# A change to a kernel

A Trainium2 kernel in raw Bass. Each change is traced through the code before it is run; then its result is given, and at the end why.

## The inputs

From the reference program:

~~~python
D_MODEL = 2048
BATCH = 1
SEQ = 256
DEPTH = 1
GRID_W = 64
CTX_LEN = 256
N_MIXERS = 3
N_MOD = 6
MLP_HIDDEN = 4 * D_MODEL
NORM_EPS = 1e-6
FNET_GROUPS = 8
FNET_GROUP_DIM = D_MODEL // FNET_GROUPS
HGRN_EXPAND = 128
HGRN_HEADS = D_MODEL // HGRN_EXPAND
HGRN_DK = HGRN_EXPAND
HGRN_DV = D_MODEL // HGRN_HEADS
HGRN_F = HGRN_HEADS * HGRN_DK
HGRN_CHUNK = 16
DIFF_HEAD_DIM = 128
DIFF_HEADS = D_MODEL // (2 * DIFF_HEAD_DIM)
DIFF_V_DIM = 2 * DIFF_HEAD_DIM
Q_BLOCK = 128
ROPE_BASE = 10000.0
F32 = jnp.float32
CHUNK = 64
HEAD_DIM = 128
N_HEADS_SB = 8
N_HEADS_FOX = 8
W_SB = N_HEADS_SB * HEAD_DIM
W_FOX = N_HEADS_FOX * HEAD_DIM
MIX_WIDTH = W_SB + W_FOX
IN_COLS = 3 * W_SB + 3 * W_FOX + N_HEADS_FOX
D_FF = 4 * D_MODEL
EPS = 1e-6
_drawn_inputs = setup_inputs
def setup_inputs(seed=0):
    out = dict(first_inputs(seed))
    for name, value in second_inputs(seed + 1).items():
        if name != "x":
            out[name + "_2"] = value
    return out
def setup_inputs(seed=0):
    import zlib
    import numpy as np
    out = dict(_drawn_inputs(seed))
    spreads = {}
    factors = {'b_mod': 3.573}
    for name, (base, spread) in spreads.items():
        noise = np.random.default_rng([zlib.crc32(name.encode()), seed]).standard_normal(out[name].shape)
        drawn = base * np.exp(spread * noise) if base else spread * noise
        out[name] = __import__('jax').numpy.asarray(drawn.astype(out[name].dtype))
    for name, factor in factors.items():
        out[name] = (out[name] * factor).astype(out[name].dtype)
    return out
~~~

## The kernel

This version passes the check below. Parts that the changes do not touch are left out, as marked.

~~~python
from collections import defaultdict
from contextlib import ExitStack, contextmanager
import numpy as np
import concourse.bass as bass
from concourse import mybir
P = 128
SEQ = 256
D = 2048
TT = SEQ // P
KT = D // P
CW = 512
NC = D // CW
HALVES = KT // 2
LEAD = 4
RAW = 4
QUARTERS = 4
HD = 128
HEADS = 8
# ... lines 19 to 29 left out
FNET_AFTER = range(2, 14)
SEQ_AHEAD = 5
GATE_ROWS = 10
# ... lines 33 to 39 stand in the diff
LAST_SLOTS = {0: (("z", 0),), 1: (("z", 1),), 2: (("mid", 0),), 3: (("z", 2), ("mid", 1), ("out", 0)),
              5: (("z", 3), ("mid", 2), ("out", 1)), 7: (("mid", 3), ("out", 2)), 8: (("out", 3),),
              10: (("turn", 0), ("turn", 1))}
# ... lines 43 to 45 left out
class Tally:
# ... lines 47 to 49 left out
    def at(self, name, d=0):
        v = self.c[name] + d
        per = self.per.get(name, 0)
        return v if self.q is None or per == 0 else self.q * per + (v - self.start * per)
    def add(self, name, k=1):
        self.c[name] += k
    def arrived(self):
        v = 16 * (self.c["raw"] // RAW + 1)
        per = 16 * (self.per.get("raw", 0) // RAW)
        return v if self.q is None or per == 0 else self.q * per + (v - self.start * per)
    @contextmanager
    def loop(self, eng, start, stop, **per):
        before = dict(self.c)
        with eng.Fori(start, stop) as q:
            self.q, self.start, self.per = q, start, per
            yield q
        self.q, self.start, self.per = None, 0, {}
        for name in set(self.c) | set(per):
            one = self.c[name] - before.get(name, 0)
            assert one == per.get(name, 0), (name, one)
            self.c[name] = before.get(name, 0) + one * (stop - start)
# ... lines 71 to 73 left out
def program(nc, x, c_in, w_mod, b_mod, norm_g, w_mlp_in, w_mlp_out, fnet_w, g_attn, w_in, b_f,
# ... lines 75 to 81 left out
    with ctx:
        def sb(name, shape, dtype=f32):
            return ctx.enter_context(nc.sbuf_tensor(name, shape, dtype))
        def sem(name):
            return ctx.enter_context(nc.semaphore(name))
        raw = sb("raw", [P, RAW, 4 * CW])
        w_high = sb("w_high", [P, LEAD, 2 * CW], f32r)
        w_low = sb("w_low", [P, LEAD, 2 * CW], f32r)
        h_both = sb("h_both", [P, KT, 2, SEQ], f32r)
        u_high = sb("u_high", [P, KT, SEQ], f32r)
        u_low = sb("u_low", [P, KT, SEQ], f32r)
        xs = sb("xs", [P, TT, D])
        acc = sb("acc", [P, TT, D])
        grow = sb("grow", [P, D])
        scr = sb("scr", [P, 2 * D])
# ... lines 97 to 113 left out
        rstd_2 = sb("rstd_2", [P, TT])
# ... lines 115 to 127 left out
        ps = ctx.enter_context(nc.psum_tensor("ps", [P, 8, CW], f32))
        def lin(n):
# ... lines 130 to 135 stand in the diff
        def mod_acc(v):
            return scr[:, 0:D] if v in (1, 3) else scr[:, D:2 * D]
        def seq_dft(g):
            g %= SEQ_AHEAD
            if g < 2:
# ... lines 141 to 148 stand in the diff
        kT = acc[:, 1, :].rearrange("p (b h s) -> p b h s", b=2, h=GH)
        vv = grow[:, :].rearrange("p (b t n) -> p b t n", b=2, t=TT)
        stage = scr[:, 0:TT * CW].rearrange("p (t n) -> p t n", t=TT)
        heads = scr[:, TT * CW:2 * TT * CW].rearrange("p (t n) -> p t n", t=TT)
        normed = scr[:, 2 * TT * CW:3 * TT * CW].rearrange("p (t n) -> p t n", t=TT)
        sel = scr[0:HEADS, 3 * TT * CW:4 * TT * CW].rearrange("p (h n) -> p h n", h=HEADS)
        zs = extra[:, 0:768].rearrange("p (b n) -> p b n", b=2)
        ew = extra[:, 768:1536].rearrange("p (b n) -> p b n", b=2)
        negc = sb("negc", [HEADS, SEQ])
# ... lines 158 to 169 left out
        mod_cols = sem("mod_cols")
# ... lines 171 to 174 left out
        seq_done, seq_taken = sem("seq_done"), sem("seq_taken")
        scaled, dft_done = sem("scaled"), sem("dft_done")
# ... lines 177 to 183 stand in the diff
        gated = sem("gated")
        x_updated = sem("x_updated")
# ... lines 186 to 202 left out
        def _(eng):
            t = Tally()
            def load(src, shape=None):
                slot = t.c["raw"] % RAW
                if t.c["raw"] >= RAW or t.q is not None:
                    eng.wait_ge(raw_used, t.at("raw", 1 - RAW))
                dst = raw[:, slot, :]
                if shape is not None:
                    dst = dst.rearrange("p (k n) -> p k n", k=4)
                eng.dma_start(dst, src).then_inc(raw_loaded[slot], 16)
# ... lines 213 to 237 left out
            def mlp_chunk(w1, w2, q, ch):
                step, j = divmod(ch, 4)
# ... lines 240 to 277 left out
            for part in range(2):
                piece = slice(part * D // 2, (part + 1) * D // 2)
                for tt, ready in ((1, final_second), (0, final_first)):
                    eng.wait_ge(ready, part + 1)
                    eng.dma_start(outv[:, tt, piece], acc[:, tt, piece]).then_inc(out_done, 16)
# ... lines 283 to 307 left out
            eng.wait_ge(o_ready, GROUPS * GH)
            eng.dma_start(grow[:, :], g_final.broadcast_to([P, D])).then_inc(grow_in, 16)
# ... lines 310 to 316 stand in the diff
                    eng.wait_ge(low_first, t.at("chunk", 0))
                else:
                    t.add("raw")
                    eng.wait_ge(raw_used, t.at("raw", 0))
                for tt in range(TT):
                    for kk in range(2):
                        k = 2 * hh + kk
                        wh = w_high[:, slot, kk * CW:(kk + 1) * CW]
# ... lines 325 to 337 stand in the diff
                    eng.wait_ge(low_first, t.at("chunk", 0))
                else:
# ... lines 340 to 355 stand in the diff
                if place:
                    eng.wait_ge(mod_cols, t.c["mod_cols"])
                for j in range(KT):
                    last = eng.matmul(ps[:, 3, place * KT + j:place * KT + j + 1],
                                      mod_acc(v)[:, j * P:(j + 1) * P], ones[:, 0:1], start=True, stop=True)
                last.then_inc(mod_read, 1)
                t.add("mod_cols")
            def sum_scale_2_by_quarters():
                for part in range(4):
# ... lines 365 to 368 left out
                    for j in range(4 * part, 4 * part + 4):
                        last = eng.matmul(ps[:, TURN_BANKS[4 + part], j:j + 1],
                                          mod_acc(4)[:, j * P:(j + 1) * P], ones[:, 0:1], start=True, stop=True)
                    last.then_inc(part_read if part < 3 else mod_read, 1)
                t.add("mod_cols")
            def sum_partitions_to_rows(v):
# ... lines 375 to 377 left out
                t.add("mod_cols")
            def turn(dst, src):
                for b in range(4):
                    last = eng.transpose(dst[:, b * P:(b + 1) * P], src[:, b * P:(b + 1) * P], ident)
                return last
            def norm_turn(first, stop):
                for i in range(first, stop):
# ... lines 385 to 387 left out
                    turn(ps[:, TURN_BANKS[i], :], acc[:, tt, j * CW:(j + 1) * CW]).then_inc(n_posed, 1)
            def plain_turn(first, stop):
                for i in range(first, stop):
                    j, tt = divmod(i, TT)
                    t.add("norm")
                    if t.c["norm"] > TT * NC + 4:
                        eng.wait_ge(n_scaled, t.c["norm"] - 4)
                    turn(side(i % 4), xs[:, tt, j * CW:(j + 1) * CW]).then_inc(n_posed, 1)
            def h_ready(hh):
                if hh % 2 == 0:
                    eng.wait_ge(n_low, t.c["stage"] + 2 + hh)
            def mlp(start, stop, mods=()):
                def mod_passed(chunk):
                    if t.c["half"] % 2 == 0 and chunk - 2 in mods:
# ... lines 402 to 409 stand in the diff
                            if c == 0:
                                h_ready(hh)
                            half_up(c, hh)
# ... lines 413 to 427 stand in the diff
            eng.transpose(side(0)[:, 0:V_ALL], junk[0:V_ALL, 0:P], cst[0:V_ALL, C_ID:C_ID + V_ALL])\
               .then_inc(vec_turned, 1)
# ... lines 430 to 432 left out
            def over_sequence(g):
                for d in range(2):
                    k = 2 * g + d
                    for tt in range(TT):
                        last = eng.matmul(side(2 * (g % 2) + d), acc[:, tt, k * P:(k + 1) * P],
                                          tables[:, tt, 0:2 * SEQ], start=(tt == 0), stop=(tt == 1))
# ... lines 439 to 447 left out
            for g in range(FG):
# ... lines 449 to 453 left out
                for e in range(2):
                    dst = lin(g)[:, 0, e * SEQ:(e + 1) * SEQ]
                    for d in range(2):
                        eng.matmul(dst, tables[:, d, e * P:(e + 1) * P], seq_dft(g)[:, d, 0:SEQ],
                                   start=(d == 0), stop=False)
                        last = eng.matmul(dst, tables[:, d, 2 * SEQ + e * P:2 * SEQ + (e + 1) * P],
                                          seq_dft(g)[:, d, SEQ:2 * SEQ], start=False, stop=(d == 1))
                last.then_inc(dft_done, 1)
            eng.wait_ge(dft_low, FG)
            t.add("raw", GATE_AHEAD)
            for c in range(NC):
# ... lines 465 to 471 stand in the diff
                    if hh % 2 and ch == GATE_ROWS:
                        sum_partitions_to_rows(2)
                t.add("summed")
            t.add("raw", KT - SHIFT_AT)
            eng.wait_ge(raw_used, t.c["raw"])
            eng.wait_ge(summed, NC)
            sum_partitions_to_columns(3, 2)
            norm_turn(0, 4)
            eng.wait_ge(mod_cols, 4)
            t.add("raw", KT)
            sum_scale_2_by_quarters()
            for i in range(4, 8):
                if i < 7:
                    eng.wait_ge(part_cols, i - 3)
                else:
                    eng.wait_ge(mod_cols, 5)
# ... lines 488 to 493 stand in the diff
                for i in range(first, stop):
                    eng.wait_ge(x_updated, TT * NC + i + 1)
                    plain_turn(i, i + 1)
            turn_updated(0, 4)
            def forget_logits():
                eng.wait_ge(f_low, 1)
                for k in range(KT):
                    piece = slice(k * HEADS, (k + 1) * HEADS)
                    both = h_both[:, k, :, :].rearrange("p e s -> p (e s)")
                    eng.matmul(side(2)[0:HEADS, :], wf_high[:, piece], both, start=(k == 0), stop=False)
                    last = eng.matmul(side(2)[0:HEADS, 0:SEQ], wf_low[:, piece], h_high[:, k, :],
# ... lines 505 to 512 left out
            def forget_sums():
# ... lines 514 to 516 left out
                eng.matmul(side(3)[0:HEADS, 0:SEQ], lf[0], cst[:, C_LE:C_LE + SEQ], start=True, stop=False)
                eng.matmul(side(3)[0:HEADS, P:SEQ], lf[1], le, start=False, stop=True)
                col = side(3)[:, SEQ:SEQ + 2 * HEADS]
# ... lines 520 to 587 left out
            def turn_qk(n, tt):
                g, r = divmod(n, 3)
                done = 4 * g + 2 * r + tt
                if tt == 0:
                    eng.wait_ge(qkv_taken, n + 1)
                if done:
                    eng.wait_ge(a_turned, done)
                if r == 0 and tt == 0 and g >= 2:
                    eng.wait_ge(m_scaled, 2 * (g - 1))
                turn(side(0), stage[:, tt, :]).then_inc(a_posed, 1)
            for n in range(3 * GROUPS):
                if n < 2:
                    eng.wait_ge(summed, t.c["summed"] - 1 + n)
                else:
                    eng.wait_ge(qkv_taken, n - 1)
                g, r = divmod(n, 3)
# ... lines 604 to 610 stand in the diff
                        turn_qk(n - 1, hh // 2)
                    if n == 0 and hh == 7:
                        forget_logits()
# ... lines 614 to 617 left out
                    if g:
                        attention(g - 1, SLOTS.get(r * HALVES + hh, ()))
            for y, (c, j) in enumerate([o for o in OUT_ORDER for _ in range(2)]):
                hh = 2 * j + y % 2
                if hh == 0:
                    if c < 2:
                        eng.wait_ge(qkv_taken, 3 * GROUPS - 1 + c)
                    else:
# ... lines 626 to 632 stand in the diff
                if y in PLAIN_TURNS:
                    j = PLAIN_TURNS[y]
                    eng.wait_ge(summed, t.c["summed"] - (y == 15))
# ... lines 636 to 639 left out
            eng.wait_ge(summed, t.c["summed"])
            plain_turn(TT * (NC - 1), TT * NC)
            t.add("stage", TT * NC)
            mlp(0, QUARTERS)
        @block.scalar
        def _(eng):
            t = Tally()
            def link(ins):
                ins.then_inc(act_link, 1)
                t.add("link")
                eng.wait_ge(act_link, t.at("link", 0))
            def high_part():
                h = t.c["high"]
# ... lines 653 to 655 left out
                if h >= LEAD or t.q is not None:
                    eng.wait_ge(half_used, t.at("high", 1 - LEAD))
                eng.activation(w_high[:, h % LEAD, :], raw[:, slot, (h % 2) * 2 * CW:(h % 2 + 1) * 2 * CW],
                               ACT.Copy).then_inc(high_ready, 1)
                t.add("high")
                if h % 2:
                    t.add("raw")
            def square_sum(src, column):
                if t.c["squared"] or t.q is not None:
                    eng.wait_ge(squared, t.at("squared", 0))
# ... lines 666 to 668 left out
            def step_squares(target, c, done):
                eng.wait_ge(summed, done)
# ... lines 671 to 679 left out
            def scale_turned(i, scale, shift):
# ... lines 681 to 685 left out
                for b in range(4):
                    k = 4 * j + b
                    bank = TURN_BANKS[i] if shift is not None else 4 + i % 4
                    src, dst = ps[:, bank, b * P:(b + 1) * P], turned[:, i % 2, b * P:(b + 1) * P]
                    if shift is None:
                        last = eng.activation(dst, src, ACT.Copy, scale=scale[:, k:k + 1])
                    else:
                        last = eng.activation(dst, src, ACT.Identity, scale=scale[:, k:k + 1],
                                              bias=shift[:, k:k + 1])
                last.then_inc(n_scaled, 1)
# ... lines 696 to 699 left out
            def mlp_body(target, mods=(), ahead=True):
                for y in range(64):
                    if y < 60 or ahead:
                        high_part()
                        if t.c["high"] % 2 == 0 and (y // 2) in mods:
                            t.add("raw")
                    c, hh = divmod(y, HALVES)
                    if hh == 7:
# ... lines 708 to 723 stand in the diff
            eng.dma_start(ident, consts[:, C_ID:C_ID + P]).then_inc(vec_in, 16)
            for src, row, rows in ((c_in, V_C, KT), (norm_g[0:1, :], V_G0, KT), (norm_g[2:3, :], V_G2, KT),
# ... lines 726 to 730 left out
            eng.dma_start(xs[:, :, :], x.rearrange("(t p) n -> p t n", p=P)).then_inc(x_in, 16)
# ... lines 732 to 736 left out
            for i in range(TT * NC):
                tt, j = divmod(i, NC)
                square_sum(xs[:, tt, j * CW:(j + 1) * CW], i)
            root()
            eng.wait_ge(rstd_ready, 1)
            for tt in range(TT):
                eng.activation(acc[:, tt, :], xs[:, tt, :], ACT.Copy, scale=rstd[:, tt:tt + 1])\
                   .then_inc(yn_ready, 1)
            for g in range(SEQ_AHEAD):
                eng.wait_ge(seq_done, g + 1 if g < SEQ_AHEAD - 1 else g + 2)
                for d in range(2):
                    last = eng.activation(seq_dft(g)[:, d, :], side(2 * (g % 2) + d), ACT.Copy)
                last.then_inc(seq_taken, 1)
            eng.wait_ge(seq_taken, SEQ_AHEAD)
            eng.wait_ge(mod_cols, 2)
            def scale_and_shift(g):
# ... lines 753 to 755 left out
                for d in range(2):
                    k = 2 * g + d
                    dst = seq_dft(g)[:, d, :]
# ... lines 759 to 767 left out
            for g in range(FG):
# ... lines 769 to 771 left out
                eng.activation(h_high[:, 2 * g:2 * g + 2, :],
                               lin(g)[:, 0, :].rearrange("p (e s) -> p e s", e=2), ACT.Copy).then_inc(dft_high, 1)
            t.add("raw", 2 * KT + GATE_AHEAD)
            def fnet_high():
                high_part()
                if t.c["high"] % 2 == 0 and t.c["high"] // 2 - 1 in FNET_AFTER:
# ... lines 778 to 780 left out
            for y in range(NC * HALVES):
                if y < NC * HALVES - LEAD:
                    fnet_high()
                if y % HALVES == 7:
                    t.add("done", 8)
                    t.add("summed")
                    step_squares(acc, y // HALVES, t.c["summed"])
# ... lines 788 to 791 left out
            eng.wait_ge(mod_cols, 4)
            for i in range(TT * NC):
                if i % 2 == 0:
                    eng.wait_ge(part_cols, i // 2 + 1) if i < 6 else eng.wait_ge(mod_cols, 5)
# ... lines 796 to 802 stand in the diff
                mlp_body(acc)
            root()
            for i in range(TT * NC):
                scale_turned(i, cols[:, V_GA:V_GA + KT], None)
            def take_qkv(n):
                g, r = divmod(n, 3)
                t.add("done", 8)
                eng.wait_ge(half_used, t.c["done"])
                if r < 2:
# ... lines 812 to 815 left out
                    dst, scale = stage, rstd_q if r == 0 else rstd
                else:
                    if g >= 2:
                        eng.wait_ge(o_ready, GH * (g - 1))
                    dst, scale = vv[:, g % 2, :, :], rstd
                for tt in range(TT):
                    last = eng.activation(dst[:, tt, :], lin(n)[:, tt, :], ACT.Copy, scale=scale[:, tt:tt + 1])
                last.then_inc(qkv_taken, 1)
            def forget_high():
                eng.wait_ge(f_raw, 48)
                eng.activation(wf_high[:, :], wf[:, :], ACT.Copy).then_inc(f_high, 1)
# ... lines 827 to 847 left out
            def take_middle(g, i):
# ... lines 849 to 855 left out
                else:
                    eng.wait_ge(mid_ready, n + 1)
                    eng.activation(probs[:, n % 2, :], side(2)[:, 0:384], ACT.Copy).then_inc(probs_ready, 1)
# ... lines 859 to 875 left out
            for n in range(3 * GROUPS):
                g, r = divmod(n, 3)
                for hh in range(HALVES):
# ... lines 879 to 890 left out
                    if g:
                        attention(g - 1, SLOTS.get(r * HALVES + hh, ()))
            for y, (c, j) in enumerate([o for o in OUT_ORDER for _ in range(2)]):
                high_part()
                if j == 3 and y % 2:
                    t.add("summed")
                    step_squares(xs, c, t.c["summed"])
# ... lines 898 to 900 left out
                        scale_turned(TT * PLAIN_TURNS[y] + tt, cols[:, V_GM:V_GM + KT], None)
            t.add("done", 8 * NC)
# ... lines 903 to 909 stand in the diff
            root()
            eng.wait_ge(rstd_ready, t.c["root"])
            eng.wait_ge(final_gained, NC)
            for part in range(2):
                piece = acc[:, 0, part * D // 2:(part + 1) * D // 2]
                eng.activation(piece, piece, ACT.Copy, scale=rstd[:, 0:1]).then_inc(final_first, 1)
        @block.vector
        def _(eng):
            t = Tally()
            def link(ins):
                ins.then_inc(vec_link, 1)
                t.add("link")
                eng.wait_ge(vec_link, t.at("link", 0))
            def low_part():
                h = t.c["low"]
                slot = t.c["raw"] % RAW
                piece = slice((h % 2) * 2 * CW, (h % 2 + 1) * 2 * CW)
                eng.wait_ge(high_ready, t.at("low", 1))
                eng.tensor_tensor(w_low[:, h % LEAD, :], raw[:, slot, piece], w_high[:, h % LEAD, :].bitcast(f32),
                                  ALU.subtract).then_inc(raw_used if h % 2 else low_first, 1)
                t.add("low")
                if h % 2:
                    t.add("raw")
            def mod_tile(v, kk):
                slot = t.c["raw"] % RAW
                eng.wait_ge(raw_loaded[slot], t.arrived())
                if t.c["raw"]:
                    eng.wait_ge(raw_used, t.at("raw", 0))
                eng.scalar_tensor_tensor(out=mod_acc(v), in0=raw[:, slot, :], scalar=silu_c[:, bass.ds(kk, 1)],
                                         in1=mod_acc(v), op0=ALU.mult, op1=ALU.add).then_inc(raw_used, 1)
                t.add("raw")
            def mod_columns(v, place):
# ... lines 942 to 944 left out
                if place == 0:
                    link(eng.tensor_copy(col, src))
                    eng.tensor_scalar(shift1[:, :], col, float(SEQ), None, ALU.mult).then_inc(mod_cols, 1)
                elif place == 2:
                    eng.tensor_copy(col, src).then_inc(mod_cols, 1)
                else:
                    eng.scalar_tensor_tensor(out=scale1[:, :], in0=src, scalar=1.0, in1=cols[:, V_G0:V_G0 + KT],
                                             op0=ALU.add, op1=ALU.mult).then_inc(mod_cols, 1)
            def mod_rows(v, loads):
                eng.wait_ge(mod_read, v + 1)
                eng.wait_ge(grow_in, 16 * loads)
                for j in range(NC):
                    piece = grow[:, j * CW:(j + 1) * CW]
                    ins = eng.tensor_tensor(piece, side(j), piece, ALU.mult)
                return ins
            def mean_square():
# ... lines 961 to 963 left out
                eng.tensor_scalar(ms[:, :], ms[:, :], 1.0 / D, EPS, ALU.mult, ALU.add).then_inc(ms_ready, 1)
# ... lines 965 to 968 left out
            def gate(c, dst=None):
                if dst is None:
                    eng.wait_ge(squared, t.c["squared"])
                else:
                    eng.wait_ge(summed, t.c["summed"])
                piece = acc[:, :, c * CW:(c + 1) * CW]
                row = grow[:, c * CW:(c + 1) * CW].unsqueeze(1).to_broadcast([P, TT, CW])
                eng.tensor_tensor(piece if dst is None else dst, piece, row, ALU.mult).then_inc(gated, 1)
                t.add("gated")
            def update(i, last=None):
                j, tt = divmod(i, TT)
                src = acc[:, tt, j * CW:(j + 1) * CW] if last is None or j < NC - 1 else last[:, tt, :]
                piece = xs[:, tt, j * CW:(j + 1) * CW]
                if i == 0:
                    eng.wait_ge(gated, t.c["gated"])
                eng.scalar_tensor_tensor(out=piece, in0=src, scalar=rstd[:, tt:tt + 1],
                                         in1=piece, op0=ALU.mult, op1=ALU.add).then_inc(x_updated, 1)
                t.add("squared")
                t.add("updated")
            def normalize(i):
                j, tt = divmod(i, TT)
                piece = slice(j * CW, (j + 1) * CW)
                if i == 0 and t.c["updated"]:
                    eng.wait_ge(x_updated, t.c["updated"])
                eng.tensor_scalar(acc[:, tt, piece], xs[:, tt, piece], rstd[:, tt:tt + 1], None, ALU.mult)\
                   .then_inc(xn_ready, 1)
            def split_h(i):
# ... lines 996 to 998 left out
                high = h_high[:, 4 * j:4 * j + 4, tt * P:(tt + 1) * P]
                eng.wait_ge(n_scaled, t.c["norm"])
                eng.tensor_copy(high, src).then_inc(n_high, 1)
# ... lines 1002 to 1021 stand in the diff
                t.add("squared", TT)
            def gain(c):
                eng.wait_ge(summed, t.at("summed", 0))
                row = grow[:, c * CW:(c + 1) * CW].unsqueeze(1).to_broadcast([P, TT, CW])
                eng.tensor_tensor(acc[:, :, c * CW:(c + 1) * CW], xs[:, :, c * CW:(c + 1) * CW], row, ALU.mult)\
                   .then_inc(final_gained, 1)
            def mlp_body(target, q=0, mods=(), ahead=True, after=None, last=None, step=add_step):
                for y in range(64):
# ... lines 1030 to 1036 stand in the diff
                        low_part()
# ... lines 1038 to 1049 stand in the diff
            eng.tensor_copy(cols[:, :], side(0)[:, 0:V_ALL]).then_inc(vec_ready, 1)
            eng.wait_ge(silu_exp, 1)
            eng.wait_ge(vec_ready, 1)
            link(eng.tensor_scalar(silu_t[:, KT:2 * KT], silu_t[:, 0:KT], 1.0, None, ALU.add))
            link(eng.reciprocal(silu_t[:, 0:KT], silu_t[:, KT:2 * KT]))
            link(eng.tensor_tensor(silu_c[:, :], silu_t[:, 0:KT], cols[:, V_C:V_C + KT], ALU.mult))
# ... lines 1056 to 1062 left out
            with t.loop(eng, 2, KT // RAW, raw=RAW) as q:
# ... lines 1064 to 1070 left out
            with t.loop(eng, 2, KT // RAW, raw=RAW) as q:
# ... lines 1072 to 1074 left out
            for i in range(GATE_AHEAD):
# ... lines 1076 to 1079 left out
                if g >= 0:
                    eng.wait_ge(dft_high, g + 1)
                    eng.tensor_tensor(h_low[:, 2 * g:2 * g + 2, :],
                                      lin(g)[:, 0, :].rearrange("p (e s) -> p e s", e=2),
                                      h_high[:, 2 * g:2 * g + 2, :].bitcast(f32), ALU.subtract).then_inc(dft_low, 1)
# ... lines 1085 to 1093 left out
            for y in range(-LEAD, NC * HALVES):
                if y < NC * HALVES - LEAD:
                    low_part()
                    ch = t.c["low"] // 2 - 1
                    if t.c["low"] % 2 == 0 and ch in FNET_AFTER:
                        next_tile()
                elif y < NC * HALVES - 1:
                    next_tile()
                if y < 0:
                    continue
# ... lines 1104 to 1110 stand in the diff
                elif y == 2 * GATE_ROWS + 5:
                    gate(0)
                elif y == 2 * GATE_ROWS + 7:
                    gate(1)
            def last_scale_tile():
# ... lines 1116 to 1118 left out
                for part in range(4):
                    piece = slice(part * CW, (part + 1) * CW)
                    sums = mod_acc(4)[:, piece]
                    eng.scalar_tensor_tensor(out=sums, in0=raw[:, slot, piece], scalar=silu_c[:, KT - 1:KT],
                                             in1=sums, op0=ALU.mult, op1=ALU.add)\
# ... lines 1124 to 1127 left out
            for i in range(left):
# ... lines 1129 to 1131 left out
                elif i == 1:
                    gate(NC - 1)
                    mean_square()
                elif i == 2:
                    invert()
                elif 3 <= i < 11:
# ... lines 1138 to 1147 left out
            for part in range(4):
                piece = slice(part * KT // 4, (part + 1) * KT // 4)
                eng.wait_ge(part_read, part + 1) if part < 3 else eng.wait_ge(mod_read, 5)
                eng.scalar_tensor_tensor(out=scale2[:, piece], in0=ps[:, TURN_BANKS[4 + part], piece], scalar=1.0,
                                         in1=cols[:, V_G2:V_G2 + KT][:, piece], op0=ALU.add, op1=ALU.mult)\
                   .then_inc(part_cols if part < 3 else mod_cols, 1)
# ... lines 1154 to 1159 left out
            with t.loop(eng, 0, MOD_LOOPS, low=64, raw=32 + len(MOD_AFTER), t=NC, done=64, squared=TT * NC,
                        summed=NC) as q:
                mlp_body(acc, q, MOD_AFTER)
            mod_rows(5, 2).then_inc(mod_cols, 1)
            for q in range(MOD_LOOPS, QUARTERS - 1):
                mlp_body(acc)
            eng.wait_ge(mod_cols, 6)
# ... lines 1167 to 1193 left out
            def forget_gate():
                eng.wait_ge(f_exp, 1)
                eng.scalar_tensor_tensor(out=fl[:, :], in0=fl[:, :], scalar=0.0, in1=fe[:, :],
                                         op0=ALU.min, op1=ALU.subtract).then_inc(f_ready, 1)
            def forget_sums():
                eng.wait_ge(c_sum, 1)
                eng.tensor_scalar(negc[:, :], side(3)[0:HEADS, 0:SEQ], -1.0, None, ALU.mult)
                eng.tensor_copy(csum[:, :], side(3)[:, SEQ:SEQ + TT * HEADS]).then_inc(c_ready, 1)
            def turned_qk(n, tt):
# ... lines 1203 to 1205 left out
                dst = (qT, kT)[r][:, g % 2, :, tt * P:(tt + 1) * P]
                eng.tensor_copy(dst, side(0).rearrange("p (h n) -> p h n", h=GH)).then_inc(a_turned, 1)
# ... lines 1208 to 1242 left out
            def take_out(g, i):
# ... lines 1244 to 1265 left out
                if i == GH - 1:
                    flat = normed.rearrange("p t (h n) -> p (t h) n", n=HD)
                    src = heads.rearrange("p t (h n) -> p (t h) n", n=HD)
                    eng.tensor_scalar(hms[:, :], hms[:, :], 1.0 / HD, EPS, ALU.mult, ALU.add).then_inc(hms_ready, 1)
# ... lines 1270 to 1273 left out
            def take_mixed(g, tt):
                src = fin[:, :].rearrange("p (b n) -> p b n", b=4)
                high = u_high[:, 4 * g:4 * g + 4, tt * P:(tt + 1) * P]
                eng.wait_ge(m_scaled, 2 * g + tt + 1)
                eng.tensor_copy(high, src).then_inc(m_high, 1)
                eng.wait_ge(m_high, 2 * g + tt + 1)
                eng.tensor_tensor(u_low[:, 4 * g:4 * g + 4, tt * P:(tt + 1) * P], src, high.bitcast(f32),
                                  ALU.subtract).then_inc(m_low, 1)
# ... lines 1282 to 1288 left out
            for n in range(3 * GROUPS):
                g, r = divmod(n, 3)
                for hh in range(HALVES):
# ... lines 1292 to 1294 left out
                    if n == 0 and hh == 5:
                        mean_square()
                        invert()
                        eng.tensor_scalar(rstd_q[:, :], rstd[:, :], float(HD) ** -0.5, None, ALU.mult)\
# ... lines 1299 to 1307 left out
                    if g:
                        attention(g - 1, SLOTS.get(r * HALVES + hh, ()))
            t.add("done", 8 * 3 * GROUPS)
            done = t.c["done"]
# ... lines 1312 to 1318 stand in the diff
                    for tt in range(TT):
                        split_h(TT * PLAIN_TURNS[y] + tt)
# ... lines 1321 to 1324 left out
            link(eng.tensor_tensor(rstd_2[:, :], rstd[:, :], rstd[:, :], ALU.mult))
            with t.loop(eng, 0, QUARTERS - 1, low=64, raw=32, t=NC, done=64, squared=TT * NC, summed=NC) as q:
                mlp_body(xs, step=add_scaled_step)
            eng.wait_ge(grow_in, 48)
            mlp_body(xs, ahead=False, after=gain, last=lambda: gain(NC - 1), step=add_scaled_step)
# ... lines 1330 to 1332 left out
            for part in range(2):
                piece = acc[:, 1, part * D // 2:(part + 1) * D // 2]
                eng.tensor_scalar(piece, piece, rstd[:, 1:2], None, ALU.mult).then_inc(final_second, 1)
def shape_constants():
# ... lines 1337 to 1343 left out
    n = np.arange(SEQ)
    angle = 2.0 * np.pi * ((n[:, None] * n[None, :]) % SEQ) / SEQ
# ... lines 1346 to 1372 left out
~~~

## The check

Each version is built for the chip and then run in the instruction-level simulator with its race detector on. The run must end, and the outputs must be finite and agree with the reference within bounds. A version can fail by a data race, a semaphore race, a deadlock, NaN or inf, wrong values, a read of memory that it has not written, or a refusal by the build. The simulator fills memory that was never written with NaN and refuses most reads of bytes that still belong to an earlier tile. The race detector takes semaphore waits and drains, with what follows from them, as order. Queue order serves between TensorE's matmuls and transposes, except in the row-tile case below; on another engine it does not order a compute instruction's write after an earlier compute instruction's read, whatever the distance. It also counts as data races, when nothing orders them, two engines on one PSUM bank and 32-partition quadrant, reads included; two matmuls from different row tiles of one tiling mode into one bank and quadrant; and two Pool instructions in which different Q7 cores both read or both write the same 16 partitions, the cores being counted from each operand's start partition. A wait on an engine's compute instruction covers its earlier compute instructions. Most reads of SBUF or PSUM bytes last written under another tensor's name are refused, padding included.

## Change 1, to the kernel above

~~~diff
--- before.py
+++ after.py
@@ -33,7 +33,7 @@
 SHIFT_AT = GATE_AHEAD + len(FNET_AFTER) - KT
 MOD_AFTER = (2, 5, 8, 11, 14, 18, 22, 26)
 MOD_LOOPS = KT // len(MOD_AFTER)
-TURN_BANKS = (0, 1, 4, 5, 6, 7, 2, 3)
+TURN_BANKS = (4, 5, 6, 7, 0, 1, 2, 3)
 SLOTS = {5: (("z", 0),), 7: (("z", 1), ("mid", 0)), 10: (("z", 2), ("mid", 1), ("out", 0)),
          13: (("z", 3), ("mid", 2), ("out", 1)), 15: (("mid", 3), ("out", 2)), 18: (("out", 3),),
          21: (("turn", 0),), 23: (("turn", 1),)}
@@ -130,6 +130,11 @@
             return ps[:, 2 * (n % 2):2 * (n % 2) + 2, :]
         def side(b):
             return ps[:, 4 + b, :]
+        def grown(c):
+            return ps[:, 4 - 4 * (c % 2):8 - 4 * (c % 2), :]
+        def shrunk(c):
+            first = (4, 6, 0, 2)[c]
+            return ps[:, first:first + 2, :]
         ident = cst[:, C_ID:C_ID + P]
         ones = cst[:, C_ONE:C_ONE + P]
         h_high, h_low = h_both[:, :, 0, :], h_both[:, :, 1, :]
@@ -141,8 +146,8 @@
                 return grow[:, g * D // 2:(g + 1) * D // 2].rearrange("p (d n) -> p d n", d=2)
             return acc[:, :, (g - 2) * CW:(g - 1) * CW]
         gated_last = scr[:, 0:TT * CW].rearrange("p (t n) -> p t n", t=TT)
-        relu = scr[:, 0:TT * CW].rearrange("p (t n) -> p t n", t=TT)
-        hidden = scr[:, TT * CW:2 * TT * CW].rearrange("p (t n) -> p t n", t=TT)
+        z_low = scr[:, 0:4 * SEQ].rearrange("p (b n) -> p b n", b=4)
+        hidden = scr[:, 4 * SEQ:8 * SEQ].rearrange("p (b n) -> p b n", b=4)
         tables = extra[:, :].rearrange("p (t n) -> p t n", t=2)
         turned = extra[:, 0:2 * CW].rearrange("p (b n) -> p b n", b=2)
         qT = acc[:, 0, :].rearrange("p (b h s) -> p b h s", b=2, h=GH)
@@ -177,7 +182,7 @@
         dft_high, dft_low = sem("dft_high"), sem("dft_low")
         acc_zero = sem("acc_zero")
         summed = sem("summed")
-        up_taken, up_ready = sem("up_taken"), sem("up_ready")
+        up_half, up_taken, up_ready = sem("up_half"), sem("up_taken"), sem("up_ready")
         t_high, t_low = sem("t_high"), sem("t_low")
         xn_ready, n_posed = sem("xn_ready"), sem("n_posed")
         n_scaled, n_high, n_low = sem("n_scaled"), sem("n_high"), sem("n_low")
@@ -310,7 +315,7 @@
         @block.tensor
         def _(eng):
             t = Tally()
-            def half(n, hh, high, low):
+            def half(out, hh, high, low):
                 slot = t.c["half"] % LEAD
                 if t.c["half"] % 2 == 0:
                     t.add("chunk")
@@ -325,13 +330,13 @@
                         wl = w_low[:, slot, kk * CW:(kk + 1) * CW]
                         ah = high[:, k, tt * P:(tt + 1) * P]
                         al = low[:, k, tt * P:(tt + 1) * P]
-                        dst = lin(n)[:, tt, :]
+                        dst = out[:, tt, :]
                         eng.matmul(dst, ah, wh, start=(k == 0), stop=False)
                         eng.matmul(dst, ah, wl, start=False, stop=False)
                         last = eng.matmul(dst, al, wh, start=False, stop=(k == KT - 1))
                 last.then_inc(half_used, 1)
                 t.add("half")
-            def half_up(n, hh):
+            def half_up(c, hh):
                 slot = t.c["half"] % LEAD
                 if t.c["half"] % 2 == 0:
                     t.add("chunk")
@@ -340,16 +345,13 @@
                     t.add("raw")
                     eng.wait_ge(raw_used, t.at("raw", 0))
                 for b in range(4):
-                    dst = lin(n)[:, b // 2, (b % 2) * SEQ:(b % 2 + 1) * SEQ]
+                    dst = grown(c)[:, b, :]
                     for kk in range(2):
                         k = 2 * hh + kk
                         wh = w_high[:, slot, kk * CW + b * P:kk * CW + (b + 1) * P]
                         wl = w_low[:, slot, kk * CW + b * P:kk * CW + (b + 1) * P]
-                        eng.matmul(dst, wh, h_high[:, k, :], start=(k == 0 and b % 2 == 0), stop=False,
-                                   skip_group_check=True)
-                        eng.matmul(dst, wh, h_low[:, k, :], start=False, stop=False, skip_group_check=True)
-                        last = eng.matmul(dst, wl, h_high[:, k, :], start=False, stop=(k == KT - 1),
-                                          skip_group_check=True)
+                        eng.matmul(dst, wh, h_both[:, k, :, :].rearrange("p e s -> p (e s)"), start=(k == 0), stop=False)
+                        last = eng.matmul(dst[:, 0:SEQ], wl, h_high[:, k, :], start=False, stop=(k == KT - 1))
                 last.then_inc(half_used, 1)
                 t.add("half")
             def sum_partitions_to_columns(v, place):
@@ -402,8 +404,11 @@
                         t.add("raw")
                 with t.loop(eng, start, stop, half=64, chunk=32, raw=32 + len(mods), summed=NC, up=NC, t=NC):
                     for c in range(NC):
-                        if c < 2:
-                            eng.wait_ge(summed, t.at("summed", c - 1))
+                        if c == 0:
+                            eng.wait_ge(n_scaled, t.c["stage"] + (TT * NC if t.c["stage"] else 4))
+                            eng.wait_ge(summed, t.at("summed", -2))
+                        elif c == 1:
+                            eng.wait_ge(summed, t.at("summed", 0))
                         else:
                             eng.wait_ge(up_taken, t.at("up", -1))
                         for hh in range(HALVES):
@@ -413,15 +418,13 @@
                             mod_passed(4 * c + hh // 2)
                         t.add("up")
                     for c in range(NC):
-                        if c < 2:
-                            eng.wait_ge(up_taken, t.at("up", c - 1))
-                        else:
-                            eng.wait_ge(summed, t.at("summed", -1))
+                        if c % 2 == 0:
+                            eng.wait_ge(up_taken, t.at("up", -1 if c == 0 else 0))
                         for hh in range(HALVES):
                             if c == 0 and hh % 2 == 0:
                                 t.add("t")
                                 eng.wait_ge(t_low, t.at("t", 0))
-                            half(c, hh, u_high, u_low)
+                            half(shrunk(c), hh, u_high, u_low)
                             mod_passed(4 * (NC + c) + hh // 2)
                         t.add("summed")
             eng.wait_ge(vec_in, 16 * 8)
@@ -465,7 +468,7 @@
                 if c >= 2:
                     eng.wait_ge(summed, c - 1)
                 for hh in range(HALVES):
-                    half(c, hh, h_high, h_low)
+                    half(lin(c), hh, h_high, h_low)
                     ch = 4 * c + hh // 2
                     if hh % 2 and ch in FNET_AFTER:
                         t.add("raw")
@@ -488,6 +491,7 @@
                 norm_turn(i, i + 1)
             mlp(0, MOD_LOOPS, MOD_AFTER)
             sum_partitions_to_rows(5)
+            eng.wait_ge(mod_cols, 6)
             mlp(MOD_LOOPS, QUARTERS)
             t.add("stage", TT * NC)
             def turn_updated(first, stop):
@@ -604,7 +608,7 @@
                 for hh in range(HALVES):
                     if n == 0:
                         h_ready(hh)
-                    half(n, hh, h_high, h_low)
+                    half(lin(n), hh, h_high, h_low)
                     if n == 0 and hh < 2:
                         turn_updated(2 * hh + 4, 2 * hh + 6)
                     if hh in (1, 3) and n % 3:
@@ -626,7 +630,7 @@
                         eng.wait_ge(summed, t.c["summed"] - 1)
                 if y % 2 == 0 and (y < 6 or j == 3):
                     eng.wait_ge(m_low, 2 * (j + 1))
-                half(c, hh, u_high, u_low)
+                half(lin(c), hh, u_high, u_low)
                 if hh == 7:
                     t.add("summed")
                 attention(GROUPS - 1, LAST_SLOTS.get(y, ()))
@@ -708,16 +712,10 @@
                         t.add("done", 8)
                         eng.wait_ge(half_used, t.at("done", 0))
                         if c < NC:
-                            t.add("up")
-                            eng.activation(relu, lin(c), ACT.Relu).then_inc(up_taken, 1)
-                            eng.wait_ge(up_taken, t.at("up", 0))
-                            if t.q is not None or t.c["t"]:
-                                eng.wait_ge(t_low, t.at("t", 0))
                             t.add("t")
-                            eng.activation(hidden, relu, ACT.Square).then_inc(up_ready, 1)
+                            eng.activation(z_low, grown(c)[:, :, SEQ:2 * SEQ], ACT.Copy).then_inc(up_half, 1)
                             eng.wait_ge(up_ready, t.at("t", 0))
-                            eng.activation(u_high[:, 4 * c:4 * c + 4, :], hidden.rearrange("p t (b n) -> p (t b) n", b=2),
-                                           ACT.Copy).then_inc(t_high, 1)
+                            eng.activation(u_high[:, 4 * c:4 * c + 4, :], hidden, ACT.Copy).then_inc(t_high, 1)
                         else:
                             t.add("summed")
                             step_squares(target, c - NC, t.at("summed", 0))
@@ -796,7 +794,7 @@
                 scale_turned(i, scale2, mcol[:, 2 * KT:3 * KT])
                 if i % 2:
                     high_part()
-            with t.loop(eng, 0, MOD_LOOPS, high=64, raw=32 + len(MOD_AFTER), t=NC, done=64, up=NC, summed=NC,
+            with t.loop(eng, 0, MOD_LOOPS, high=64, raw=32 + len(MOD_AFTER), t=NC, done=64, summed=NC,
                         squared=TT * NC):
                 mlp_body(acc, MOD_AFTER)
             for q in range(MOD_LOOPS, QUARTERS):
@@ -903,7 +901,7 @@
             for tt in range(TT):
                 scale_turned(TT * (NC - 1) + tt, cols[:, V_GM:V_GM + KT], None)
             root()
-            with t.loop(eng, 0, QUARTERS - 1, high=64, raw=32, t=NC, done=64, up=NC, summed=NC,
+            with t.loop(eng, 0, QUARTERS - 1, high=64, raw=32, t=NC, done=64, summed=NC,
                         squared=TT * NC):
                 mlp_body(xs)
             mlp_body(xs, ahead=False)
@@ -1002,20 +1000,20 @@
                 eng.wait_ge(n_high, t.c["norm"])
                 eng.tensor_tensor(h_low[:, 4 * j:4 * j + 4, tt * P:(tt + 1) * P], src, high.bitcast(f32),
                                   ALU.subtract).then_inc(n_low, 1)
-            def add_step(target, n, c):
+            def add_step(target, out, c):
                 eng.wait_ge(half_used, t.at("done", 0))
                 piece = (acc if target is None else target)[:, :, c * CW:(c + 1) * CW]
                 if target is None:
-                    eng.tensor_copy(piece, lin(n)).then_inc(summed, 1)
-                else:
-                    eng.tensor_tensor(piece, lin(n), piece, ALU.add).then_inc(summed, 1)
+                    eng.tensor_copy(piece, out).then_inc(summed, 1)
+                else:
+                    eng.tensor_tensor(piece, out, piece, ALU.add).then_inc(summed, 1)
                 t.add("summed")
                 t.add("squared", TT)
-            def add_scaled_step(target, n, c):
+            def add_scaled_step(target, out, c):
                 eng.wait_ge(half_used, t.at("done", 0))
                 for tt in range(TT):
                     piece = target[:, tt, c * CW:(c + 1) * CW]
-                    last = eng.scalar_tensor_tensor(out=piece, in0=lin(n)[:, tt, :], scalar=rstd_2[:, tt:tt + 1],
+                    last = eng.scalar_tensor_tensor(out=piece, in0=out[:, tt, :], scalar=rstd_2[:, tt:tt + 1],
                                                     in1=piece, op0=ALU.mult, op1=ALU.add)
                 last.then_inc(summed, 1)
                 t.add("summed")
@@ -1030,7 +1028,7 @@
                     if y % HALVES == 7:
                         t.add("done", 8)
                         if y // HALVES >= NC:
-                            step(target, y // HALVES, y // HALVES - NC)
+                            step(target, shrunk(y // HALVES - NC), y // HALVES - NC)
                     if y == 63 and last is not None:
                         last()
                     if y < 60 or ahead:
@@ -1038,12 +1036,17 @@
                         if t.c["low"] % 2 == 0 and (y // 2) in mods:
                             mod_tile(5, q * len(mods) + mods.index(y // 2))
                     c, hh = divmod(y, HALVES)
+                    if 1 <= c <= NC and hh == 0:
+                        t.add("t")
+                        eng.wait_ge(up_half, t.at("t", 0))
+                        eng.tensor_tensor(z_low, grown(c - 1)[:, :, 0:SEQ], z_low, ALU.add).then_inc(up_taken, 1)
+                        eng.wait_ge(up_taken, t.at("t", 0))
+                        eng.scalar_tensor_tensor(out=hidden, in0=z_low, scalar=0.0, in1=z_low, op0=ALU.max,
+                                                 op1=ALU.mult).then_inc(up_ready, 1)
                     if 1 <= c <= NC and hh == 1:
-                        t.add("t")
                         eng.wait_ge(t_high, t.at("t", 0))
                         piece = slice(4 * (c - 1), 4 * c)
-                        eng.tensor_tensor(u_low[:, piece, :], hidden.rearrange("p t (b n) -> p (t b) n", b=2),
-                                          u_high[:, piece, :].bitcast(f32), ALU.subtract).then_inc(t_low, 1)
+                        eng.tensor_tensor(u_low[:, piece, :], hidden, u_high[:, piece, :].bitcast(f32), ALU.subtract).then_inc(t_low, 1)
                     if after is not None and hh == 1 and c > NC:
                         after(c - 1 - NC)
             eng.wait_ge(vec_turned, 1)
@@ -1104,7 +1107,7 @@
                 c, hh = divmod(y, HALVES)
                 if hh == 7:
                     t.add("done", 8)
-                    add_step(None, c, c)
+                    add_step(None, lin(c), c)
                 if y == 2 * GATE_ROWS + 3:
                     mod_rows(2, 1).then_inc(mod_cols, 1)
                     eng.wait_ge(mod_cols, 3)
@@ -1312,7 +1315,7 @@
             for y, (c, j) in enumerate([o for o in OUT_ORDER for _ in range(2)]):
                 if j == 3 and y % 2:
                     t.c["done"] = done + y + 1
-                    add_step(xs, c, c)
+                    add_step(xs, lin(c), c)
                 low_part()
                 attention(GROUPS - 1, LAST_SLOTS.get(y, ()))
                 if y in PLAIN_TURNS:
~~~

### Trace

1. The hunks in order.
- `TURN_BANKS` becomes (4,5,6,7,0,1,2,3).
- New views: `grown(c)` is banks 4-7 for even c and 0-3 for odd c. `shrunk(c)` is banks 4-5, 6-7, 0-1, 2-3.
- `z_low` is scr columns 0:1024 and `hidden` is 1024:2048, both [P,4,256].
- New semaphore `up_half`.
- PE `half` takes an output view. `half_up` uses one 512-column matmul over `h_both` and one 256-column matmul per k.
- PE mlp waits are rewritten on `n_scaled`, `summed` and `up_taken`, and a `mod_cols` 6 wait is added.
- `half(lin(...))` appears at the fnet, qkv and out callers.
- Scalar: Relu and Square are gone. It copies to `z_low`, waits `up_ready`, then copies to `u_high`. `up` leaves its loop counts.
- Vector: `add_step` and `add_scaled_step` take a view. A new block at hh == 0 adds, then squares the relu; `t.add("t")` moves there.

2. TURN_BANKS. `norm_turn(0, 4)` now writes banks 4-7. Are 6 and 7 still being read by `mod_rows(2, 1)`? That runs on Vector at y = 23 of fnet. PE has waited `summed` NC, whose last increment is Vector's at y = 31, so the read is covered. The quarters go to banks 0-3 after `eng.wait_ge(mod_cols, 4)`, which also frees bank 3 of its place-2 columns. Turns i = 4..7 wait for `part_cols` 1, 2, 3 and `mod_cols` 5, one per bank. Closed.

3. `half_up` arithmetic. Columns 0:256 collect wh·h_high + wl·h_high, and columns 256:512 collect wh·h_low. The sum is the old three-term product. `start=(k == 0)` clears one bank, owned by one b, so no other group's bits are cleared (the Trainium skill on PSUM: `first_mm` clears the bits of the whole bank on the quadrants written). The output is 512 fp32, one bank. The upper columns get no `stop`; the PSUM page says that flag has no effect on hardware, and `forget_logits` has the same shape of group. Values are right.

4. PE waits for PSUM reuse, first MLP, PE `summed` = 4 at entry.
- q=0, c=0 waits `n_scaled` 4 (banks 4-7 read by Scalar) and `summed` 2. For c=1, `h_ready(6)` has already waited `n_low` 8, so banks 0-3 are free of turns.
- q=1, c=0 waits 4+4-2 = 6, meaning shrunk(0) and shrunk(1) of q=0 are added, freeing banks 4-7. c=1 waits 8, freeing 0-3.
- c=2 waits `up_taken` 1 (grown(0)), c=3 waits 2 (grown(1)).
- Down c=0 waits 3, freeing banks 4-7 from grown(2). c=2 waits 4, freeing 0-3 from grown(3).
- Final MLP: stage 16, `n_scaled` 24, all plain turns.

All are consistent. Scalar's read of the upper columns precedes `up_half`, which Vector waits before its `up_taken` instruction, so that wait also covers Scalar.

5. `mod_rows(5, 2)` reads banks 4-7. The new PE wait on `mod_cols` 6 puts grown(0) of the next loop after it. Vector reaches `mod_rows` without needing PE beyond `sum_partitions_to_rows(5)`, so this wait makes no cycle.

6. Vector's write of `hidden` against its own earlier read in the `u_low` subtraction: is the write after the read ordered? At c=1 the read is at y = 9. The `low_part` at y = 10 and 11 is awaited by PE halves up to 15, `half_used` 16 is awaited by Scalar before its `up_half`, and Vector waits that. Ordered. `t_high` covers Scalar's read. `z_low` is rewritten by Scalar only after it has waited the previous `up_ready`. The in-place add is followed by the `up_taken` wait. It has one PSUM operand and one SBUF operand, both fp32, so it is legal. `max(z,0)*z` equals relu squared.

7. Now the new handshake between Scalar and Vector. Scalar at each y runs `high_part()` first, and at hh == 7 does:
   `eng.activation(z_low, ...).then_inc(up_half, 1)` then `eng.wait_ge(up_ready, t.at("t", 0))`.
   `up_ready` is now incremented only by Vector in the block `if 1 <= c <= NC and hh == 0`, so c=0 is served at Vector's y = 8. Within Vector's y iteration the order is: step, then `low_part()`, then `mod_tile`, then the new block. Does `low_part()` at y = 8 need something Scalar has not issued?

8. Counts relative to a body. The final bodies are `mlp_body(xs, ahead=False)` and `mlp_body(xs, ahead=False, after=gain, ...)`. Each issues parts only for y < 60, while PE consumes 64 halves, so exactly 4 parts precede the body on each engine (LEAD = 4, with `high_part` waiting `t.at("high", 1 - LEAD)`).
- Looped bodies issue 64 and consume 64, so the lead of 4 is the same at each of their starts.
- Scalar at the end of its y = 7 `high_part`: 4 + 8 = 12 high parts issued, numbers 1..12.
- Vector before y = 8: 4 + 8 = 12 low parts done. At y = 8, `low_part` executes `eng.wait_ge(high_ready, t.at("low", 1))`, which is the 13th high part.
- High part 13 is issued by Scalar at y = 8, after its y = 7 wait on `up_ready`.
- That `up_ready` is issued by Vector at y = 8, after the wait for high part 13.

9. Can the cycle be avoided? It could only if Scalar led Vector by one more part. In the first MLP, Scalar enters with the four high parts of the `if i % 2: high_part()` loop. Vector's matching `low_part` calls before that body are in left-out lines, so the exact lead there is not printed. In the final MLP both engines issue 60 parts in the last body and 64 in each looped one. PE needs all 64 low parts, and Vector can make no more low parts than Scalar makes high ones, so the lead is 4 on both. No lag is left. Engine queues issue in order, so Vector cannot pass its blocked wait to reach the new block.

10. Do the other engines help? PE can finish halves up to the 12 whose parts exist and then waits for low part 13. The loader only fills raw slots. Neither increments `high_ready` or `up_ready`. The replaced code did not have the cycle: Scalar incremented `up_ready` itself, and Vector's part in the exchange came at hh == 1, after Scalar had issued `t_high`. Even `t_low` was awaited one chunk later.

11. Remaining callers: `lin(c)` and `lin(n)` at fnet, qkv and out keep their banks 0-3. The removal of `up` from Scalar's `per` matches the removed `t.add("up")`, so the builder's count assertion holds. On Vector `t` is added four times per body, once each at c = 1..4, matching `t=NC`.

12. Weighing. The bank reuse, the arithmetic and the write-after-read orders close. The fault met is the two-engine cycle of steps 7 and 8: Vector waits `high_ready` for the part Scalar will issue next, and Scalar waits `up_ready`, which Vector issues only afterwards. With the equal lead it does not depend on timing, and it should appear at the first up-projection chunk of the first MLP, or in the final MLP at the latest. The forecast is that the run does not end.

Verdict before the run: it deadlocks (chance of passing: 4 in 100).

### Result

The version deadlocked.

~~~text
DeadlockException: Deadlock detected!
simulate(): machine quiescent with 39 timeline(s) still parked — deadlock:
  core 0 I-10535: parked on SemWait { wait: SyncWait { sync_type: semaphore, id: 105, ant_name: Some("high_ready"), wait_mode: sem_ge_reg, wait_value: None, wait_reg: Some("DVE_tmp_10532") }, receive_overhead_ns: 7 }
  core 0 I-12464: parked on SemWait { wait: SyncWait { sync_type: semaphore, id: 104, ant_name: Some("raw_used"), wait_mode: sem_ge_reg, wait_value: None, wait_reg: Some("SP_tmp_429") }, receive_overhead_ns: 0 }
  core 0 I-1346: parked on SemWait { wait: SyncWait { sync_type: semaphore, id: 127, ant_name: Some("mod_read"), wait_mode: sem_ge_imm, wait_value: Some(6), wait_reg: None }, receive_overhead_ns: 8 }
  core 0 I-2267: parked on SemWait { wait: SyncWait { sync_type: semaphore, id: 106, ant_name: Some("low_first"), wait_mode: sem_ge_reg, wait_value: None, wait_reg: Some("PE_tmp_2264") }, receive_overhead_ns: 29 }
[cut]
~~~

## Trying a fix

Steps 7 and 8 found it. The `high_ready` wait through `DVE_tmp_10532` is Vector's `low_part` at y = 8. PE's `low_first` and SP's `raw_used` waits follow from it. Serving `up_half` at hh == 7, after part 12, breaks the cycle; the message is cut.

~~~diff
--- before.py
+++ after.py
@@ -1037,8 +1037,8 @@
                             mod_tile(5, q * len(mods) + mods.index(y // 2))
                     c, hh = divmod(y, HALVES)
-                    if 1 <= c <= NC and hh == 0:
+                    if c < NC and hh == 7:
                         t.add("t")
                         eng.wait_ge(up_half, t.at("t", 0))
-                        eng.tensor_tensor(z_low, grown(c - 1)[:, :, 0:SEQ], z_low, ALU.add).then_inc(up_taken, 1)
+                        eng.tensor_tensor(z_low, grown(c)[:, :, 0:SEQ], z_low, ALU.add).then_inc(up_taken, 1)
                         eng.wait_ge(up_taken, t.at("t", 0))
                         eng.scalar_tensor_tensor(out=hidden, in0=z_low, scalar=0.0, in1=z_low, op0=ALU.max,
~~~

Vector now waits `up_half` holding 12 low parts; Scalar's copy needs only `half_used` 8, so `up_ready` comes before either engine needs part 13. Later chunks keep that margin of four. `t` still rises four times per body, and the `hidden` read at hh == 1 stays ordered before the next write through PE and Scalar. The main risk is a race or wrong value that the early deadlock hid, perhaps resting on left-out lines. Chance of passing: 88 in 100.

The patched version passed the check.

The run confirms that serving `up_half` at hh == 7 cures the cycle; the patched version was not run on a chip. The order added is no more than the handshake needs, and the two-product scheme and its bank plan stay. It takes no freedom from Vector: low part 13 waits for high part 13, which stands behind the copy to `z_low` in Scalar's queue in both versions. The pass also removes the forecast's worry about a hidden race. No other printed place needs the same mend.

## Why change 1 failed

An engine that runs its queue in order cannot reach an increment that stands behind its own blocked wait. An exchange between two such engines therefore ends only if each result is issued before its engine needs something that the other issues after waiting for that result.

Before the change this held in the printed lines. Scalar incremented `up_ready` itself after its Square, and Vector's part came at hh == 1, when `t_high` stood in Scalar's queue ahead of the next part. By the code the failing version is a closed cycle of semaphore waits, so a chip would hang too (not run).

The trace in hindsight. The forecast was right, and for the right cause. Steps 7 and 8 decided it, and their count of 12 parts on each engine holds. Recounted, 6 for `summed` at q = 1 and 24 for `n_scaled` in the final MLP hold as well.

Step 9 left Vector's lead before the first MLP open because its calls are in left-out lines. The stall on `high_ready` shows that no spare lead saved it, and the pending `mod_read` 6 points to the first loop, where step 12 had allowed "the final MLP at the latest". The bank, arithmetic and ordering checks of steps 2 to 6 fit the patched version, which passed.

To carry over. When work between two in-order engines is moved so that one now waits for the other's result, count the parts each has issued at that wait, and check that the instruction giving the result does not stand behind a wait for the next part.
